# A change to a kernel

A Trainium2 kernel in Tile. Each change is traced through the code before it is run; then its result is given, and at the end why.

## The inputs

From the reference program:

~~~python
D_MODEL = 1024
BATCH = 1
SEQ = 512
DEPTH = 2
CHUNK = 64
QBLK = 128
POOL_WIDTH = D_MODEL
POOL_GROUPS = 4
POOL_GROUP = POOL_WIDTH // POOL_GROUPS
POOL_WINDOWS = (2, 4, 8, 16)
DIFF_QK_DIM = 128
DIFF_V_DIM = 2 * DIFF_QK_DIM
DIFF_HEADS = D_MODEL // DIFF_V_DIM
DIFF_QK_WIDTH = DIFF_HEADS * 2 * DIFF_QK_DIM
DIFF_V_WIDTH = DIFF_HEADS * DIFF_V_DIM
ROT_DIM = DIFF_QK_DIM // 4
ROPE_THETA = 500000.0
N_BRANCHES = 2
IN_WIDTH = POOL_WIDTH + 2 * DIFF_QK_WIDTH + DIFF_V_WIDTH + N_BRANCHES * D_MODEL
FFN_HIDDEN = -(-8 * D_MODEL // (3 * 256)) * 256
NORM_EPS = 1e-6
kernel_name = "hybrid_pool_diffattn_gated_block"
_drawn_inputs = setup_inputs
def setup_inputs(seed: int = 0) -> dict:
    key = jax.random.key(seed)
    ks = jax.random.split(key, 16)
    f32 = jnp.float32
    nrm = lambda k, shp, std: jax.random.normal(k, shp, f32) * std
    return {
        "x": jax.random.normal(ks[0], (BATCH, SEQ, D_MODEL), f32),
        "norm1_g": 1.0 + nrm(ks[1], (DEPTH, D_MODEL), 0.02),
        "w_in": nrm(ks[2], (DEPTH, D_MODEL, IN_WIDTH), D_MODEL ** -0.5),
        "q_norm_g": 1.0 + nrm(ks[3], (DEPTH, DIFF_QK_DIM), 0.02),
        "k_norm_g": 1.0 + nrm(ks[4], (DEPTH, DIFF_QK_DIM), 0.02),
        "lam_q1": nrm(ks[5], (DEPTH, DIFF_QK_DIM), 0.1),
        "lam_k1": nrm(ks[6], (DEPTH, DIFF_QK_DIM), 0.1),
        "lam_q2": nrm(ks[7], (DEPTH, DIFF_QK_DIM), 0.1),
        "lam_k2": nrm(ks[8], (DEPTH, DIFF_QK_DIM), 0.1),
        "subln_g": 1.0 + nrm(ks[9], (DEPTH, DIFF_V_DIM), 0.02),
        "pool_w": nrm(ks[10], (DEPTH, POOL_GROUPS, POOL_GROUP, POOL_GROUP), POOL_GROUP ** -0.5),
        "pool_scale": 1.0 + nrm(ks[11], (DEPTH, POOL_WIDTH), 0.02),
        "w_out": nrm(ks[12], (DEPTH, D_MODEL, D_MODEL), D_MODEL ** -0.5),
        "norm2_g": 1.0 + nrm(ks[13], (DEPTH, D_MODEL), 0.02),
        "w_ffn_in": nrm(ks[14], (DEPTH, D_MODEL, 2 * FFN_HIDDEN), D_MODEL ** -0.5),
        "w_ffn_out": nrm(ks[15], (DEPTH, FFN_HIDDEN, D_MODEL), FFN_HIDDEN ** -0.5),
    }
def setup_inputs(seed=0):
    import zlib
    import numpy as np
    out = dict(_drawn_inputs(seed))
    spreads = {}
    factors = {'q_norm_g': 6.743,
     'k_norm_g': 6.864,
     'lam_k2': 4.866,
     'subln_g': 5.255,
     'pool_scale': 4.975,
     'norm2_g': 3.154}
    for name, (base, spread) in spreads.items():
        noise = np.random.default_rng([zlib.crc32(name.encode()), seed]).standard_normal(out[name].shape)
        drawn = base * np.exp(spread * noise) if base else spread * noise
        out[name] = __import__('jax').numpy.asarray(drawn.astype(out[name].dtype))
    for name, factor in factors.items():
        out[name] = (out[name] * factor).astype(out[name].dtype)
    return out
~~~

## The kernel

This version passes the check below.

~~~python
import heapq
import math
from contextlib import ExitStack
import concourse.bass as bass
import concourse.tile as tile
from concourse import mybir
from concourse.masks import make_identity
from concourse._compat import with_exitstack
F32 = mybir.dt.float32
F32R = mybir.dt.float32r
BF16 = mybir.dt.bfloat16
AF = mybir.ActivationFunctionType
ALU = mybir.AluOpType
AX = mybir.AxisListType
PSUM = bass.MemoryType.PSUM
P = 128
D = 1024
S = 512
L = 2
NT = S // P
KD = D // P
QK = 128
VD = 256
CHUNK = 64
ROT = 32
HALF = ROT // 2
THETA = 500000.0
FF = 2816
EPS = 1e-6
WINDOWS = (2, 4, 8, 16)
MASKED = -3.0e38
RAWS, SPLITS = 7, 6
WARM = 11
ROUNDS = ((0, 8), (8, 16), (16, 22))
R_QG, R_LAM, R_SG = 0, 256, 768
ORDER = (3, 2, 1, 0)
HIDDEN_AT = {0: "u", 2: "m", 4: "pr", 6: "us", 8: "mj", 10: "u", 12: "m", 14: "pr", 16: "us", 18: "u", 20: "m"}
QK_WAIT, SCORE_WAIT, PROB_WAIT, AV_WAIT, NORM_WAIT, MERGE_WAIT = 20400, 33600, 25200, 11400, 15000, 15000
def weight_plan():
    plan = []
    def block(name, layer, cols, k0=0, k1=KD):
        for k in range(k0, k1, 2):
            plan.append((name, layer, k, 2, cols))
    def span(*parts):
        return [c for a, n in parts for c in range(a, a + n)]
    def qk(j):
        return span((1024 + 256 * j, 256), (2048 + 256 * j, 256))
    def vg(j):
        return span((3072 + 256 * j, 256), (5120 + 256 * j, 256))
    def ug(j):
        return span((256 * j, 256), (4096 + 256 * j, 256))
    for layer in range(L):
        def out(heads):
            for cb in range(2):
                for j in heads:
                    block("w_out", layer, span((512 * cb, 512)), 2 * j, 2 * j + 2)
        for i, j in enumerate(ORDER):
            block("w_in", layer, qk(j))
            if i >= 2:
                out(ORDER[i - 2:i - 1])
            block("w_in", layer, vg(j))
            if i:
                block("w_in", layer, ug(ORDER[i - 1]))
        block("w_in", layer, ug(ORDER[3]))
        out(ORDER[2:])
        def ffn_in(f, parts):
            cols = span((P * f, 256)), span((FF + P * f, 256))
            for k, up in parts:
                plan.append(("w_ffn_in", layer, k, 4, cols[up]))
        def ffn_out(f0, f1):
            for cb in range(2):
                block("w_ffn_out", layer, span((512 * cb, 512)), f0, f1)
        for part in ((0, 0), (4, 0)):
            for f in (0, 2):
                ffn_in(f, (part,))
        for r, (f0, f1) in enumerate(ROUNDS):
            for f in range(f0, f1, 2):
                ffn_in(f, ((0, 0), (0, 1), (4, 1), (4, 0))[1 if f < 4 else 0:3 if f < 4 else 4])
                if r and f == f0:
                    ffn_out(*ROUNDS[r - 1])
        ffn_out(*ROUNDS[-1])
    return plan
@with_exitstack
def trunk_kernel(
    ctx: ExitStack,
    tc: tile.TileContext,
    x: bass.AP,
    x_t: bass.AP,
    wts: bass.AP,
    pool_w: bass.AP,
    gains: bass.AP,
    rows: bass.AP,
    scales: bass.AP,
    tables: bass.AP,
    out: bass.AP,
):
    nc = tc.nc
    const = ctx.enter_context(tc.tile_pool(name="const", bufs=1))
    sb = ctx.enter_context(tc.tile_pool(name="sb", bufs=1))
    ps = ctx.enter_context(tc.tile_pool(name="ps", bufs=1, space=PSUM))
    def mm_ps():
        return ps.tile([P, 512], F32, name="mm", tag="mm", bufs=3)
    def s_ps():
        return ps.tile([P, 512], F32, name="sc", tag="sc", bufs=2)
    def tr_ps():
        return ps.tile([P, 512], F32, name="tr", tag="tr", bufs=2)
    oy = ps.tile([P, 2, VD], F32, name="oy", tag="oy")
    turns = [0]
    def o_ps():
        turns[0] += 1
        return oy[:, turns[0] % 2, :]
    const.tile([P, 32], F32, name="pad")
    ident = const.tile([P, P], F32, name="ident")
    tab = const.tile([P, 2 * NT * ROT + 4 * 16], F32, name="tab")
    stats = const.tile([P, 5, NT], F32, name="stats")
    mhalf = const.tile([P, 4], F32, name="mhalf")
    scale = const.tile([P, L * KD + KD], F32, name="scale")
    neglam = [const.tile([P, 1], F32, name=f"nl{i}") for i in range(L)]
    l2s = [const.tile([P, 2], F32, name=f"l2{i}") for i in range(L)]
    const.tile([P, 40], F32, name="pad2")
    cos_t = tab[:, :NT * ROT].rearrange("p (t r) -> p t r", t=NT)
    sin_t = tab[:, NT * ROT:2 * NT * ROT].rearrange("p (t r) -> p t r", t=NT)
    inv_t = tab[:, 2 * NT * ROT:].rearrange("p (j c) -> p j c", j=4)
    for tag, width, bufs in (("ss", 1, 4), ("r", 4, 4), ("ss4", 4, 4), ("st", 2, 4), ("mx", 2, 4), ("rc", 2, 4), ("sso", 1, 4),
                             ("head", 16, 2)):
        sb.tile([P, width], F32, name=tag, tag=tag, bufs=bufs)
    for tag in ("m1", "m2"):
        sb.tile([P, 4, ROT], F32, name=tag, tag=tag, bufs=2)
    res = [sb.tile([P, D], F32, name=f"res{t}", tag=f"res{t}") for t in range(NT)]
    lams = [sb.tile([P, 2, 2, QK], F32, name="lv", tag="up", bufs=2) for i in range(L)]
    sb.tile([P, 16 + S], F32, name="us", tag="us", bufs=2)
    def spread(row):
        return row.partition_broadcast(P)
    qkg, sg = {}, {}
    def head_gains(layer):
        g = sb.tile([P, 2 * QK + VD], F32, name="hg", tag=f"hg{layer}")
        qkg[layer], sg[layer] = g[:, :2 * QK], g[:, 2 * QK:]
        nc.sync.dma_start(qkg[layer], spread(rows[layer][R_QG:R_QG + 2 * QK]))
        nc.sync.dma_start(sg[layer], spread(rows[layer][R_SG:R_SG + VD]))
    def lambdas():
        for layer in range(L):
            lam_init = 0.8 - 0.6 * math.exp(-0.3 * layer)
            lv, nl = lams[layer], neglam[layer]
            lp = sb.tile([P, 2, QK], F32, name="lp", tag="qn", bufs=3)
            nc.vector.tensor_mul(lp, lv[:, :, 0, :], lv[:, :, 1, :])
            l2 = l2s[layer]
            nc.vector.tensor_reduce(l2, lp, axis=AX.X, op=ALU.add)
            nc.scalar.activation(l2, l2, AF.Exp)
            nc.vector.tensor_sub(nl, l2[:, 1:2], l2[:, 0:1])
            nc.vector.tensor_scalar_add(nl, nl, -lam_init)
    plan = weight_plan()
    at = [0]
    transfers = []
    def split(hi, lo, src):
        ins = nc.scalar.copy(hi, src)
        nc.vector.tensor_sub(lo, src, hi.bitcast(F32))
        return ins
    def split_half(hi, lo, src):
        nc.scalar.activation(hi, src, AF.Copy, scale=0.5)
        nc.vector.scalar_tensor_tensor(lo, src, 0.5, hi.bitcast(F32), op0=ALU.mult, op1=ALU.subtract)
    def piece(raw=None):
        i = at[0]
        at[0] += 1
        if raw is None:
            raw = sb.tile([P, 2, 512], F32, name="raw", tag="raw", bufs=RAWS)
        transfers.append(nc.sync.dma_start(raw.rearrange("p a b -> p (a b)"), wts[i]))
        hi = sb.tile([P, 2, 512], F32R, name="whi", tag="whi", bufs=SPLITS)
        lo = sb.tile([P, 2, 512], F32R, name="wlo", tag="wlo", bufs=SPLITS)
        split(hi, lo, raw)
        return [(hi[:, a, :], lo[:, a, :]) for a in range(2)]
    def loaded():
        i = at[0]
        at[0] += 1
        raw = sb.tile([P, 4, VD], F32, name="raw", tag="raw", bufs=RAWS)
        nc.sync.dma_start(raw.rearrange("p a b -> p (a b)"), wts[i])
        return i, raw
    def parts(src, piece_no=None):
        hi = sb.tile([P, 4, VD], F32R, name="whi", tag="whi", bufs=SPLITS)
        lo = sb.tile([P, 4, VD], F32R, name="wlo", tag="wlo", bufs=SPLITS)
        if piece_no is None:
            split(hi, lo, src)
        else:
            nc.scalar.copy(hi, src)
            nc.scalar.activation(lo, src, AF.Copy, scale=-1.0)
            nc.gpsimd.dma_start(lo.rearrange("p a b -> p (a b)"), wts[piece_no], accum_op=ALU.add)
        return hi, lo
    def wblock(n):
        return [pair for _ in range(n // 2) for pair in piece()]
    clock = [0]
    waiting = []
    count = [0]
    running = [False]
    def later(delay, what):
        heapq.heappush(waiting, (clock[0] + delay, count[0], what))
        count[0] += 1
    def run_due(done=None):
        if running[0]:
            return
        running[0] = True
        while waiting and (waiting[0][0] <= clock[0] if done is None else not done()):
            heapq.heappop(waiting)[2]()
        running[0] = False
        assert done is None or done()
    def product(acc, pairs):
        n = len(pairs)
        for i, ((ah, al), (bh, bl)) in enumerate(pairs):
            run_due()
            nc.tensor.matmul(acc, lhsT=ah, rhs=bh, start=i == 0, stop=False)
            nc.tensor.matmul(acc, lhsT=ah, rhs=bl, start=False, stop=False)
            nc.tensor.matmul(acc, lhsT=al, rhs=bh, start=False, stop=i == n - 1)
            clock[0] += 3 * acc.shape[-1]
    def pair_product(acc, a, b, start):
        for i in range(2):
            for k in range(4):
                run_due()
                ah, al = (x[:, k, i * P:(i + 1) * P] for x in a)
                bh, bl = (x[:, k, :] for x in b)
                nc.tensor.matmul(acc[:, i, :], lhsT=ah, rhs=bh, start=start and not i and not k, stop=False,
                                 skip_group_check=True)
                nc.tensor.matmul(acc[:, i, :], lhsT=ah, rhs=bl, start=False, stop=False, skip_group_check=True)
                last = nc.tensor.matmul(acc[:, i, :], lhsT=al, rhs=bh, start=False, stop=i == 1 and k == 3,
                                        skip_group_check=True)
                clock[0] += 3 * acc.shape[-1]
        return last
    def transpose(dst, src):
        nc.tensor.transpose(dst, src, ident)
        clock[0] += 2 * P
    def rsqrt_mean(ss, n, width, times=(1.0,), eps=None):
        r = sb.tile([P, width], F32, name="r", tag="r", bufs=4)
        part = width // len(times)
        for i, f in enumerate(times):
            cs = slice(i * part, (i + 1) * part)
            e = EPS / (f * f) if eps is None else eps[i]
            nc.vector.tensor_scalar(r[:, cs], ss[:, cs], 1.0 / (n * f * f), e, op0=ALU.mult, op1=ALU.add)
        nc.gpsimd.tensor_tensor(r, r, mhalf[:, :width], op=ALU.pow)
        return r
    def small(name, width=1):
        return sb.tile([P, width], F32, name=name, tag=name, bufs=4)
    ready = set()
    def need(*keys):
        run_due(lambda: all(k in ready for k in keys))
    def gain_row(i):
        g = [sb.tile([P, 512], F32, name="g", tag="tb", bufs=2) for _ in range(2)]
        for h in range(2):
            nc.sync.dma_start(g[h], spread(gains[i][h * 512:(h + 1) * 512]))
        return g
    def normed(key, t, xh, xl, g, into=None):
        xs = sb.tile([P, D], F32, name="xs", tag="mj", bufs=2)
        ss = small("ss")
        nc.scalar.activation(xs, res[t], AF.Square, accum_out=ss)
        r = rsqrt_mean(ss, D, 1)
        for half in range(2):
            cs = slice(half * 512, (half + 1) * 512)
            nc.vector.scalar_tensor_tensor(xs[:, cs], res[t][:, cs], r, g[half], op0=ALU.mult, op1=ALU.mult)
        def turn():
            tvs = []
            for half in range(2):
                tp = tr_ps()
                for i in range(4):
                    k = half * 4 + i
                    transpose(tp[:, i * P:(i + 1) * P], xs[:, k * P:(k + 1) * P])
                tv = tp.rearrange("p (k c) -> p k c", k=4)
                tvs.append(tv)
                if into is None:
                    ks = slice(half * 4, half * 4 + 4)
                    copied = split(xh[:, ks, t * P:(t + 1) * P], xl[:, ks, t * P:(t + 1) * P], tv)
            if into is not None:
                copied = into(t, tvs)
            ready.add((key, t))
            return copied
        later(NORM_WAIT, turn)
    class Quarters:
        def __init__(self):
            four = [sb.tile([P, 4, 4, VD], F32R, name="xq" + p, tag="x" + p) for p in "hl"]
            two = [sb.tile([P, 2, 4, VD], F32R, name="xr" + p, tag="qk", bufs=2) for p in "hl"]
            one = [sb.tile([P, 4, VD], F32R, name="xt" + p, tag="v", bufs=2) for p in "hl"]
            self.b11, self.b21, self.b22, self.t1 = ([x[:, i] for x in four] for i in range(4))
            self.t2, self.t3 = ([x[:, i] for x in two] for i in range(2))
            self.t4 = one
            self.raw = {}
        def put(self, t, tvs):
            cs = slice(t % 2 * P, (t % 2 + 1) * P)
            def out(to, src):
                return split(to[0][:, :, cs], to[1][:, :, cs], src)
            if t < 2:
                for half, to in ((0, self.b11), (1, self.b21)):
                    raw = sb.tile([P, 4, P], F32, name="xw", tag=f"pr{half}", bufs=2)
                    nc.scalar.copy(raw, tvs[half])
                    self.raw[t, half] = raw
                    last = out(to, raw)
                return last
            r11, r21 = self.raw[t - 2, 0], self.raw[t - 2, 1]
            def temp(tag, bufs):
                return sb.tile([P, 4, P], F32, name="xd", tag=tag, bufs=bufs)
            t1, t2, t3, t4 = temp("us", 2), temp("us", 2), temp("ta", 2), temp("ta", 2)
            nc.vector.tensor_sub(t1, tvs[0], r11)
            nc.vector.tensor_sub(t2, tvs[1], t1)
            out(self.t2, t2)
            out(self.t1, t1)
            b22 = temp("up", 2)
            nc.scalar.copy(b22, tvs[1])
            nc.vector.tensor_sub(t3, b22, tvs[0])
            out(self.b22, b22)
            out(self.t3, t3)
            nc.vector.tensor_sub(t4, r21, t2)
            return out(self.t4, t4)
    def new_xT():
        xh = sb.tile([P, KD, S], F32R, name="xh", tag="xh")
        xl = sb.tile([P, KD, S], F32R, name="xl", tag="xl")
        return xh, xl
    def pair(name, tag, n):
        return [sb.tile([P, n, S], F32R, name=name + part, tag=tag, bufs=2) for part in "hl"]
    def rotate(qn, t):
        ca = cos_t[:, t, :].unsqueeze(1).broadcast_to([P, 4, ROT])
        m1 = sb.tile([P, 4, ROT], F32, name="m1", tag="m1", bufs=2)
        m2 = sb.tile([P, 4, ROT], F32, name="m2", tag="m2", bufs=2)
        nc.vector.tensor_mul(m1, qn[:, :, :ROT], ca)
        for a in range(2):
            sa = sin_t[:, t, a * HALF:(a + 1) * HALF].unsqueeze(1).broadcast_to([P, 4, HALF])
            b = (1 - a) * HALF
            nc.vector.tensor_mul(m2[:, :, a * HALF:(a + 1) * HALF], qn[:, :, b:b + HALF], sa)
        nc.vector.tensor_add(qn[:, :, :ROT], m1, m2)
    def token(t):
        return slice(t * P, (t + 1) * P)
    nc.scalar.dma_start(scale, scales)
    cold = sb.tile([P, 512], BF16, name="cold", tag="mt", bufs=3)
    nc.vector.memset(cold, 0.0)
    loaded_table = sb.tile([P, 1], F32, name="table", tag="sso", bufs=4)
    nc.scalar.activation(loaded_table, cold[:, :1], AF.Square)
    make_identity(nc, ident)
    nc.gpsimd.memset(mhalf, -0.5)
    warm = mm_ps()
    for _ in range(WARM):
        nc.tensor.matmul(warm, lhsT=cold[:, :P], rhs=cold, start=True, stop=True)
    xh, xl = new_xT()
    wraws = [sb.tile([P, 4, 512], F32, name="raw4", tag="qk", bufs=2) for _ in range(2)]
    first_acc = [tr_ps(), tr_ps(), s_ps(), s_ps()]
    squares = []
    ones = sb.tile([P, P], F32, name="ones", tag="mt", bufs=3)
    nc.vector.memset(ones, 1.0)
    def token_stats():
        sq = sb.tile([P, S], F32, name="sq2", tag="ta", bufs=2)
        nc.vector.tensor_add(sq, squares[0][:, 0, :], squares[0][:, 1, :])
        ss = mm_ps()[:, :NT]
        for t in range(NT):
            nc.tensor.matmul(ss[:, t:t + 1], lhsT=sq[:, token(t)], rhs=ones[:, :1], start=True, stop=True)
        nc.vector.tensor_scalar(stats[:, 0, :], ss, 1.0 / D, EPS, op0=ALU.mult, op1=ALU.add)
        nc.vector.tensor_scalar_mul(stats[:, 3, :], stats[:, 0, :], EPS * QK)
        nc.vector.tensor_scalar_mul(stats[:, 4, :], stats[:, 0, :], EPS)
        nc.gpsimd.tensor_tensor(stats[:, 1, :], stats[:, 0, :], mhalf, op=ALU.pow)
        nc.vector.tensor_scalar_mul(stats[:, 2, :], stats[:, 1, :], 0.5)
    def first_step(i):
        xr = sb.tile([P, 2, S], F32, name="xr", tag="raw", bufs=RAWS)
        wr = wraws[i // 2][:, i % 2 * 2:(i % 2 + 1) * 2, :]
        hi = sb.tile([P, 2, 512], F32R, name="whi", tag="whi", bufs=SPLITS)
        lo = sb.tile([P, 2, 512], F32R, name="wlo", tag="wlo", bufs=SPLITS)
        assert at[0] == i
        at[0] += 1
        for ks in ((slice(0, 1), slice(1, 2)) if not i else (slice(0, 2),)):
            nc.sync.dma_start(xr[:, ks, :], x_t[i].rearrange("p (a s) -> p a s", a=2)[:, ks, :])
            nc.sync.dma_start(wr[:, ks, :], wts[i].rearrange("p (a s) -> p a s", a=2)[:, ks, :])
        for ks in ((slice(0, 1), slice(1, 2)) if not i else (slice(0, 2),)):
            split(hi[:, ks, :], lo[:, ks, :], wr[:, ks, :])
            for a in range(ks.start, ks.stop):
                k = 2 * i + a
                g = scale[:, L * KD + k:L * KD + k + 1]
                if k:
                    nc.scalar.activation(xh[:, k, :], xr[:, a, :], AF.Copy, scale=g)
                else:
                    nc.vector.tensor_scalar_mul(xh[:, k, :], xr[:, a, :], g)
                nc.vector.scalar_tensor_tensor(xl[:, k, :], xr[:, a, :], g, xh[:, k, :].bitcast(F32), op0=ALU.mult, op1=ALU.subtract)
        sq = sb.tile([P, 2, S], F32, name="sq", tag="mj", bufs=2)
        nc.scalar.activation(sq, xr, AF.Square)
        if i:
            nc.vector.tensor_add(squares[0], squares[0], sq)
        else:
            squares.append(sq)
        return [(2 * i + a, hi[:, a, :], lo[:, a, :]) for a in range(2)]
    def first_products(t, steps):
        for k, wh, wl in steps:
            ah, al = xh[:, k, token(t)], xl[:, k, token(t)]
            nc.tensor.matmul(first_acc[t], lhsT=ah, rhs=wh, start=not k, stop=False)
            nc.tensor.matmul(first_acc[t], lhsT=al, rhs=wh, start=False, stop=False)
            nc.tensor.matmul(first_acc[t], lhsT=ah, rhs=wl, start=False, stop=k == KD - 1)
            clock[0] += 3 * 512
    steps = [first_step(i) for i in range(KD // 2)]
    for step in steps[0] + steps[1]:
        for t in range(NT):
            first_products(t, [step])
    nc.sync.dma_start(tab, tables)
    head_gains(0)
    ready.update(("x0", t) for t in range(NT))
    rms_row = sb.tile([P, S], F32, name="rr", tag="hg1")
    def spread_rms():
        diag = sb.tile([P, S], F32, name="diag", tag="ta", bufs=2)
        for t in range(NT):
            nc.vector.tensor_scalar_mul(diag[:, token(t)], ident, stats[:, 1, t:t + 1])
        row = mm_ps()
        nc.tensor.matmul(row, lhsT=ones, rhs=diag, start=True, stop=True)
        clock[0] += 4 * S
        nc.scalar.copy(rms_row, row)
    later(2 * QK_WAIT, spread_rms)
    for layer in range(L):
        lam_init = 0.8 - 0.6 * math.exp(-0.3 * layer)
        if layer:
            head_gains(layer)
        def x_tok(t):
            return [(xh[:, k, token(t)], xl[:, k, token(t)]) for k in range(KD)]
        def x_all(t0=0, t1=NT):
            return [(xh[:, k, t0 * P:t1 * P], xl[:, k, t0 * P:t1 * P]) for k in range(KD)]
        def cut(pairs, c0, c1):
            return [(h[:, c0:c1], l[:, c0:c1]) for h, l in pairs]
        def attention(j, before, then):
            if before is not None:
                need(*((layer, before, "s", t) for t in range(NT)))
            qh, ql = pair("q", "qk", 4)
            mj = sb.tile([P, 2, S], F32, name="mj", tag="mj", bufs=2)
            def v_at(v, t):
                return v[:, t // 2, t % 2 * VD:(t % 2 + 1) * VD]
            def turn(t, qn):
                tp = tr_ps()
                for h in range(4):
                    transpose(tp[:, h * P:(h + 1) * P], qn[:, h, :])
                split(qh[:, :, token(t)], ql[:, :, token(t)], tp.rearrange("p (h c) -> p h c", h=4))
                later(SCORE_WAIT, lambda: scores(t))
            def scores(t):
                width = (t + 1) * P
                prob = []
                st = small("st", 2)
                mx = small("mx", 2)
                for c in range(2):
                    sc = s_ps()
                    product(sc[:, :width], [(
                        (qh[:, c, token(t)], ql[:, c, token(t)]), (qh[:, 2 + c, :width], ql[:, 2 + c, :width]))])
                    nc.vector.memset(sc[:CHUNK, width - CHUNK:width], MASKED)
                    nc.vector.tensor_reduce(mx[:, c:c + 1], sc[:, :width], axis=AX.X, op=ALU.max, negate=True)
                    pr = sb.tile([P, S], F32, name="pr", tag=f"pr{c}", bufs=2)
                    nc.scalar.activation(pr[:, :width], sc[:, :width], AF.Exp, bias=mx[:, c:c + 1], accum_out=st[:, c:c + 1])
                    prob.append(pr[:, :width])
                rc = small("rc", 2)
                nc.vector.reciprocal(rc, st)
                nc.vector.tensor_mul(rc[:, 1:2], rc[:, 1:2], neglam[layer])
                nc.vector.tensor_scalar_mul(prob[1], prob[1], rc[:, 1:2])
                nc.vector.scalar_tensor_tensor(prob[0], prob[0], rc[:, 0:1], prob[1], op0=ALU.mult, op1=ALU.add)
                later(PROB_WAIT, lambda: turn_prob(t, prob[0]))
                ready.add((layer, j, "s", t))
            def turn_prob(t, pr):
                tp = tr_ps()
                for k in range(t + 1):
                    transpose(tp[:, token(k)], pr[:, token(k)])
                ah = sb.tile([P, S], F32R, name="ah", tag="ah")
                al = sb.tile([P, S], F32R, name="al", tag="al")
                width = (t + 1) * P
                split(ah[:, :width], al[:, :width], tp[:, :width])
                later(AV_WAIT, lambda: weighted(t, ah, al))
            def weighted(t, ah, al):
                if (layer, j, "v", t) not in ready:
                    later(2400, lambda: weighted(t, ah, al))
                    return
                o = o_ps()
                product(o, [((ah[:, token(k)], al[:, token(k)]), (v_at(vh, k), v_at(vl, k))) for k in range(t + 1)])
                ss = small("sso")
                m = sb.tile([P, VD], F32, name="mt", tag="mt", bufs=3)
                nc.scalar.activation(m, o, AF.Square, accum_out=ss)
                r = rsqrt_mean(ss, VD, 1, (1.0 - lam_init,))
                nc.vector.scalar_tensor_tensor(m, o, r, sg[layer], op0=ALU.mult, op1=ALU.mult)
                nc.vector.scalar_tensor_tensor(m, tb[t // 2][:, t % 2, :], 1.0, m, op0=ALU.add, op1=ALU.mult)
                ready.add((layer, j, "o", t))
                later(MERGE_WAIT, lambda: turn_out(t, m))
            def turn_out(t, m):
                tp = tr_ps()
                for a in range(2):
                    transpose(tp[:, a * P:(a + 1) * P], m[:, a * P:(a + 1) * P])
                nc.scalar.copy(mj[:, :, token(t)], tp[:, :VD].rearrange("p (a c) -> p a c", a=2))
                ready.add((layer, j, "mj", t))
            at_start = not layer and j == ORDER[0]
            if not at_start:
                w = wblock(KD)
            for t in range(NT):
                if at_start:
                    acc = first_acc[t]
                    first_products(t, steps[2] + steps[3])
                    if not t:
                        token_stats()
                else:
                    need((f"x{layer}", t))
                    acc = mm_ps()
                    product(acc, list(zip(x_tok(t), w)))
                qn = sb.tile([P, 4, QK], F32, name="qn", tag="qn", bufs=3)
                ss = small("ss4", 4)
                for h in range(4):
                    nc.scalar.activation(qn[:, h, :], acc[:, h * QK:(h + 1) * QK], AF.Square, accum_out=ss[:, h:h + 1])
                r = rsqrt_mean(ss, QK, 4, (QK ** -0.5, 1.0), None if layer else [stats[:, i, t:t + 1] for i in (3, 4)])
                for h in range(4):
                    g = qkg[layer][:, h // 2 * QK:(h // 2 + 1) * QK]
                    nc.vector.scalar_tensor_tensor(
                        qn[:, h, :], acc[:, h * QK:(h + 1) * QK], r[:, h:h + 1], g, op0=ALU.mult, op1=ALU.mult)
                rotate(qn, t)
                later(15000 + 6500 * t if at_start else QK_WAIT, lambda t=t, qn=qn: turn(t, qn))
                if not t and then is not None:
                    then()
            if before is not None:
                need(*((layer, before, "o", t) for t in range(NT)))
            vh, vl = pair("v", "v", 2)
            tb = [sb.tile([P, 2, VD], F32, name="tb", tag="tb", bufs=2) for _ in range(2)]
            w = wblock(KD)
            if at_start:
                with tc.issue_after(transfers[-1].ins):
                    for i in range(L):
                        nc.sync.dma_start(lams[i].rearrange("p a b c -> p (a b c)"), spread(rows[i][R_LAM:R_LAM + 4 * QK]))
                    for t in range(NT):
                        nc.sync.dma_start(res[t], x[token(t), :])
                lambdas()
            for t in range(NT):
                acc = mm_ps()
                product(acc, list(zip(x_tok(t), w)))
                if layer:
                    split(v_at(vh, t), v_at(vl, t), acc[:, :VD])
                else:
                    rms = stats[:, 1, t:t + 1]
                    nc.scalar.activation(v_at(vh, t), acc[:, :VD], AF.Copy, scale=rms)
                    nc.vector.scalar_tensor_tensor(
                        v_at(vl, t), acc[:, :VD], rms, v_at(vh, t).bitcast(F32), op0=ALU.mult, op1=ALU.subtract)
                nc.scalar.activation(tb[t // 2][:, t % 2, :], acc[:, VD:], AF.Tanh, scale=0.5 if layer else stats[:, 2, t:t + 1])
                ready.add((layer, j, "v", t))
            return mj
        def pool_weights(j):
            raw = sb.tile([P, 2, VD], F32, name="pwr", tag="raw", bufs=RAWS)
            nc.scalar.dma_start(raw.rearrange("p a b -> p (a b)"), pool_w[layer, j])
            hi = sb.tile([P, 2, VD], F32R, name="pwh", tag="pwh")
            lo = sb.tile([P, 2, VD], F32R, name="pwl", tag="pwl")
            split(hi, lo, raw)
            return [(hi[:, a, :], lo[:, a, :]) for a in range(2)]
        def windowed(j, c, acc, uh, ul):
            window = WINDOWS[j]
            up = sb.tile([P, 16 + S], F32, name="up", tag="up", bufs=2)
            nc.vector.memset(up[:, :16], 0.0)
            if layer:
                nc.scalar.copy(up[:, 16:], acc)
            else:
                nc.vector.tensor_mul(up[:, 16:], acc, rms_row)
            prev, step, n = up, 1, 0
            while step < window:
                cur = sb.tile([P, 16 + S], F32, name="us", tag="us", bufs=2)
                nc.vector.memset(cur[:, :16], 0.0)
                nc.vector.tensor_add(cur[:, 16:], prev[:, 16:], prev[:, 16 - step:16 + S - step])
                prev, step, n = cur, step * 2, n + 1
            head = sb.tile([P, 16], F32, name="head", tag="head", bufs=2)
            nc.vector.tensor_mul(head, prev[:, 16:32], inv_t[:, j, :])
            nc.vector.scalar_tensor_tensor(
                prev[:, 32:], prev[:, 32:], 1.0 / window, up[:, 32:], op0=ALU.mult, op1=ALU.subtract)
            nc.vector.tensor_sub(prev[:, 16:32], head, up[:, 16:32])
            split(uh[:, c, :], ul[:, c, :], prev[:, 16:])
        def merged(j, mj, mh, ml):
            w = wblock(KD)
            pw = pool_weights(j)
            uh, ul = pair("u", "u", 2)
            for c in range(2):
                acc = mm_ps()
                product(acc, list(zip(cut(w, c * P, (c + 1) * P), x_all())))
                windowed(j, c, acc, uh, ul)
            gates = []
            for c in range(2):
                acc = mm_ps()
                product(acc, list(zip(cut(w, VD + c * P, VD + (c + 1) * P), x_all())))
                ta = sb.tile([P, S], F32, name="ta", tag="ta", bufs=2)
                if layer:
                    nc.scalar.activation(ta, acc, AF.Tanh, scale=0.5)
                else:
                    nc.vector.tensor_mul(ta, acc, rms_row)
                    nc.scalar.activation(ta, ta, AF.Tanh, scale=0.5)
                gates.append(ta)
            need(*((layer, j, "mj", t) for t in range(NT)))
            for c in range(2):
                y = mm_ps()
                product(y, list(zip(cut(pw, c * P, (c + 1) * P), [(uh[:, a, :], ul[:, a, :]) for a in range(2)])))
                ta = gates[c]
                k = KD * layer + 2 * j + c
                nc.vector.scalar_tensor_tensor(ta, ta, 1.0, y, op0=ALU.add, op1=ALU.mult)
                nc.vector.scalar_tensor_tensor(ta, ta, scale[:, k:k + 1], mj[:, c, :], op0=ALU.mult, op1=ALU.add)
                split_half(mh[:, c, :], ml[:, c, :], ta)
        def add_out(pairs, t, cb, parts=1, store=False):
            n = 512 // parts
            for i in range(parts):
                here = mm_ps()[:, :n]
                product(here, [(a, (b[0][:, i * n:(i + 1) * n], b[1][:, i * n:(i + 1) * n])) for a, b in pairs])
                cs = slice(cb * 512 + i * n, cb * 512 + (i + 1) * n)
                nc.vector.tensor_add(res[t][:, cs], here, res[t][:, cs])
                if store:
                    nc.sync.dma_start(out[token(t), cs], res[t][:, cs])
        hidden = {}
        def swiglu(to, h, gate, up):
            th = sb.tile([P, 2, VD], F32, name="th", tag="tb", bufs=2)
            nc.scalar.activation(th, gate, AF.Tanh, scale=0.5)
            nc.vector.scalar_tensor_tensor(th, th, 1.0, gate, op0=ALU.add, op1=ALU.mult)
            nc.vector.scalar_tensor_tensor(th, th, 0.5, up, op0=ALU.mult, op1=ALU.mult)
            cs = slice(h * VD, (h + 1) * VD)
            for i in range(2):
                split(to[i][0][:, cs], to[i][1][:, cs], th[:, i, :])
        def hidden_pair(f0):
            tag = HIDDEN_AT[f0]
            if tag in ("u", "m", "mj"):
                hh, hl = (sb.tile([P, 2, S], F32R, name="f" + part, tag=tag, bufs=2) for part in "hl")
                return [(hh[:, i, :], hl[:, i, :]) for i in range(2)]
            tags = (("pr0", 2), ("pr1", 2)) if tag == "pr" else (("up", 2), ("us", 2))
            out = []
            for tg, bufs in tags:
                out.append([sb.tile([P, S], F32R, name="f" + part, tag=tg, bufs=bufs) for part in "hl"])
            return out
        class Ffn:
            def __init__(self, f0):
                self.f0 = f0
                self.sets = {}
            def gate_raw(self, k):
                if k:
                    self.n12, self.r12 = loaded()
                else:
                    self.n11, self.r11 = loaded()
            def gate(self, k, piece_no=None):
                self.sets[1 + k] = parts(self.r12 if k else self.r11, piece_no)
            def sums(self, a12=False):
                _, r21 = loaded()
                n22, r22 = loaded()
                if a12:
                    self.gate_raw(1)
                s1 = sb.tile([P, 4, VD], F32, name="ws", tag="raw", bufs=RAWS)
                if a12:
                    self.gate(0, self.n11)
                nc.vector.tensor_add(s1, r21, r22)
                nc.vector.tensor_sub(r21, self.r11, r21)
                nc.vector.tensor_sub(self.r11, s1, self.r11)
                self.sets[6] = parts(self.r11)
                if not a12:
                    self.sets[4] = parts(r22, n22)
                self.sets[5] = parts(s1)
                if a12:
                    self.gate(1, self.n12)
                else:
                    self.sets[7] = parts(r21)
                nc.vector.tensor_sub(self.r12, self.r12, self.r11)
                if a12:
                    self.sets[7] = parts(r21)
                self.sets[3] = parts(self.r12)
                if a12:
                    self.sets[4] = parts(r22, n22)
                self.to = hidden_pair(self.f0)
                for i in range(2):
                    hidden[self.f0 + i] = self.to[i]
            def temp(self, tag, bufs=1):
                return sb.tile([P, 2, VD], F32, name="c" + tag, tag=tag, bufs=bufs)
            def p(self, n, acc, start=True):
                q = quarters[-1]
                x = {1: q.b11, 2: q.b21, 3: q.b22, 4: q.t4, 5: q.t1, 6: q.t2, 7: q.t3}[n]
                return pair_product(acc, self.sets[n], x, start)
            def first(self):
                self.a = s_ps().rearrange("p (i c) -> p i c", i=2)
                self.p(1, self.a)
                self.x1 = self.temp("qn", 3)
                nc.scalar.copy(self.x1, self.a)
            def second(self):
                self.p(2, self.a, False)
            def rest(self, second=False):
                b, c = (mm_ps().rearrange("p (i c) -> p i c", i=2) for _ in range(2))
                self.p(6, b)
                x2 = self.temp("qn", 3)
                nc.vector.tensor_add(x2, b, self.x1)
                self.p(5, c)
                p5 = self.temp("ah")
                nc.scalar.copy(p5, c)
                if second:
                    self.second()
                self.p(7, b, False)
                x3 = self.temp("ta", 2)
                nc.vector.tensor_add(x3, b, self.x1)
                third = self.p(3, c, False)
                c22 = self.temp("pwl")
                nc.vector.tensor_add(c22, x3, p5)
                c12 = self.temp("al")
                nc.vector.tensor_add(c12, c, x2)
                swiglu(self.to, 1, c12, c22)
                d = tr_ps().rearrange("p (i c) -> p i c", i=2)
                with tc.issue_after(third.ins):
                    self.p(4, d)
                c21 = self.temp("pwh")
                nc.vector.tensor_add(c21, d, x3)
                swiglu(self.to, 0, self.a, c21)
        quarters, early = [], []
        def project_out(heads, last):
            w = [wblock(2 * len(heads)) for cb in range(2)]
            if last:
                quarters.append(Quarters())
                g = gain_row(2 * layer + 1)
                early.extend(Ffn(f0) for f0 in (0, 2))
                for f in early:
                    f.gate_raw(0)
                for f in early:
                    f.gate_raw(1)
                for f in early:
                    f.gate(0, f.n11)
                for f in early:
                    f.gate(1)
            for t in range(NT):
                for cb in range(2):
                    add_out([((ms[j][0][:, a, token(t)], ms[j][1][:, a, token(t)]), w[cb][2 * i + a])
                             for i, j in enumerate(heads) for a in range(2)], t, cb)
                if last:
                    normed(f"h{layer}", t, None, None, g, quarters[-1].put)
        ms, mjs = {}, {}
        def mix(i):
            j = ORDER[i]
            if i == 2:
                need(*((layer, ORDER[3], "s", t) for t in range(NT)))
                ms[j] = pair("m", "qk", 4)
            else:
                ms[j] = pair("m", "m", 2)
            merged(j, mjs[j], *ms[j])
        for i, j in enumerate(ORDER):
            then = (lambda: project_out(ORDER[i - 2:i - 1], False)) if i >= 2 else None
            mjs[j] = attention(j, ORDER[i - 1] if i else None, then)
            if i:
                mix(i - 1)
        mix(3)
        project_out(ORDER[2:], True)
        def ffn_in(f0):
            x = Ffn(f0)
            x.gate_raw(0)
            x.sums(True)
            x.first()
            x.rest(True)
        def ffn_start():
            need(*((f"h{layer}", t) for t in range(2)))
            for x in early:
                x.first()
            for x in early:
                x.second()
            need(*((f"h{layer}", t) for t in range(2, 4)))
            for x in early:
                x.sums()
            for x in early:
                x.rest()
        def ffn_out(f0, f1, last):
            nonlocal xh, xl
            for cb in range(2):
                w = wblock(f1 - f0)
                if last and cb and layer + 1 < L:
                    xh, xl = new_xT()
                    g = gain_row(2 * layer + 2)
                for t in range(NT):
                    end = last and layer == L - 1
                    add_out([((hidden[f][0][:, token(t)], hidden[f][1][:, token(t)]), w[f - f0]) for f in range(f0, f1)],
                            t, cb, 2 if end and cb and t == NT - 1 else 1, end)
                    if last and cb and not end:
                        normed(f"x{layer + 1}", t, xh, xl, g)
        for r, (f0, f1) in enumerate(ROUNDS):
            for f in range(f0, f1, 2):
                if f >= 4:
                    ffn_in(f)
                elif not f:
                    ffn_start()
                if r and f == f0:
                    ffn_out(*ROUNDS[r - 1], False)
        ffn_out(*ROUNDS[-1], True)
    assert at[0] == len(plan) and not waiting
def constants():
    import numpy as np
    f = np.float32
    pos = np.arange(S, dtype=f)
    inv_freq = np.power(f(THETA), -np.arange(0, ROT, 2, dtype=f) / f(ROT)).astype(f)
    ang = pos[:, None] * inv_freq[None, :]
    cos, sin = np.cos(ang).astype(f), np.sin(ang).astype(f)
    def by_token(a):
        return a.reshape(NT, P, ROT).transpose(1, 0, 2).reshape(P, NT * ROT)
    a = by_token(np.concatenate([cos, cos], 1))
    b = by_token(np.concatenate([-sin, sin], 1))
    c = np.stack([f(1) / np.minimum(np.arange(16, dtype=f) + f(1), f(w)) for w in WINDOWS])
    c = np.broadcast_to(c.reshape(1, -1), (P, 64))
    return np.ascontiguousarray(np.concatenate([a, b, c], 1).astype(f))
def kernel(**inputs):
    import numpy as np
    import concourse.bacc as bacc
    from concourse.bass_utils import run_bass_kernel_spmd
    given = {k: np.asarray(v) for k, v in inputs.items()}
    plan = weight_plan()
    wts = np.empty((len(plan), P, 2, 512), np.float32)
    for i, (name, layer, k, n, cols) in enumerate(plan):
        part = given[name][layer][k * P:(k + n) * P, cols]
        wts[i] = part.reshape(n, P, len(cols)).transpose(1, 0, 2).reshape(P, 2, 512)
    pool_w = given["pool_w"].reshape(L, 4, 2, P, VD).transpose(0, 1, 3, 2, 4)
    gains = np.stack([given["norm1_g"], given["norm2_g"]], 1).reshape(L * 2, D)
    rows = np.concatenate(
        [given[n] for n in ("q_norm_g", "k_norm_g", "lam_q1", "lam_k1", "lam_q2", "lam_k2", "subln_g")], 1)
    arrays = {
        "in_x": given["x"].reshape(S, D),
        "in_x_t": given["x"].reshape(S, KD // 2, 2, P).transpose(1, 3, 2, 0).reshape(KD // 2, P, 2 * S),
        "in_wts": wts.reshape(len(plan), P, 1024),
        "in_pool_w": pool_w.reshape(L, 4, P, 2 * VD),
        "in_gains": gains,
        "in_rows": rows,
        "in_scales": np.concatenate([given["pool_scale"].reshape(L * KD, P), given["norm1_g"][0].reshape(KD, P)]).T,
        "in_tables": constants(),
    }
    arrays = {k: np.ascontiguousarray(v) for k, v in arrays.items()}
    nc = bacc.Bacc("TRN2", target_bir_lowering=False, num_devices=1, dynamic_dma_scratch_size=1024)
    args = [nc.dram_tensor(k, v.shape, mybir.dt.from_np(v.dtype), kind="ExternalInput").ap() for k, v in arrays.items()]
    args.append(nc.dram_tensor("out_0", (S, D), F32, kind="ExternalOutput").ap())
    with tile.TileContext(nc) as tc:
        trunk_kernel(tc, *args)
    r = run_bass_kernel_spmd(nc, [arrays], core_ids=[0])
    return r.results[0]["out_0"].reshape(1, S, D)
~~~

## The check

Each version is built for the chip and then run in the instruction-level simulator with its race detector on. The run must end, and the outputs must be finite and agree with the reference within bounds. A version can fail by a data race, a semaphore race, a deadlock, NaN or inf, wrong values, a read of memory that it has not written, or a refusal by the build. The simulator fills memory that was never written with NaN and refuses most reads of bytes that still belong to an earlier tile. Tile gives a tile its slot at its first write; tiles of one tag take their slots in the order in which the code first writes them, while other ready work may be reordered; a deadlock over slots is found when the kernel is built.

## Change 1, to the kernel above

~~~diff
--- before.py
+++ after.py
@@ -151,9 +151,11 @@
     plan = weight_plan()
     at = [0]
     transfers = []
+    last_hi, last_lo = [], []
+    first_v = []
     def split(hi, lo, src):
         ins = nc.scalar.copy(hi, src)
-        nc.vector.tensor_sub(lo, src, hi.bitcast(F32))
+        last_lo[:] = [nc.vector.tensor_sub(lo, src, hi.bitcast(F32))]
         return ins
     def split_half(hi, lo, src):
         nc.scalar.activation(hi, src, AF.Copy, scale=0.5)
@@ -166,7 +168,7 @@
         transfers.append(nc.sync.dma_start(raw.rearrange("p a b -> p (a b)"), wts[i]))
         hi = sb.tile([P, 2, 512], F32R, name="whi", tag="whi", bufs=SPLITS)
         lo = sb.tile([P, 2, 512], F32R, name="wlo", tag="wlo", bufs=SPLITS)
-        split(hi, lo, raw)
+        last_hi[:] = [split(hi, lo, raw)]
         return [(hi[:, a, :], lo[:, a, :]) for a in range(2)]
     def loaded():
         i = at[0]
@@ -399,7 +401,7 @@
         nc.tensor.matmul(row, lhsT=ones, rhs=diag, start=True, stop=True)
         clock[0] += 4 * S
         nc.scalar.copy(rms_row, row)
-    later(2 * QK_WAIT, spread_rms)
+    later(4 * QK_WAIT, spread_rms)
     for layer in range(L):
         lam_init = 0.8 - 0.6 * math.exp(-0.3 * layer)
         if layer:
@@ -421,7 +423,11 @@
                 tp = tr_ps()
                 for h in range(4):
                     transpose(tp[:, h * P:(h + 1) * P], qn[:, h, :])
-                split(qh[:, :, token(t)], ql[:, :, token(t)], tp.rearrange("p (h c) -> p h c", h=4))
+                with ExitStack() as behind:
+                    if at_start and t:
+                        for ins in first_v:
+                            behind.enter_context(tc.issue_after(ins))
+                    split(qh[:, :, token(t)], ql[:, :, token(t)], tp.rearrange("p (h c) -> p h c", h=4))
                 later(SCORE_WAIT, lambda: scores(t))
             def scores(t):
                 width = (t + 1) * P
@@ -474,8 +480,9 @@
                 nc.scalar.copy(mj[:, :, token(t)], tp[:, :VD].rearrange("p (a c) -> p a c", a=2))
                 ready.add((layer, j, "mj", t))
             at_start = not layer and j == ORDER[0]
-            if not at_start:
-                w = wblock(KD)
+            w = wblock(KD)
+            if at_start:
+                first_v.extend(i.ins for i in last_hi + last_lo)
             for t in range(NT):
                 if at_start:
                     acc = first_acc[t]
@@ -503,14 +510,14 @@
                 need(*((layer, before, "o", t) for t in range(NT)))
             vh, vl = pair("v", "v", 2)
             tb = [sb.tile([P, 2, VD], F32, name="tb", tag="tb", bufs=2) for _ in range(2)]
-            w = wblock(KD)
-            if at_start:
+            if not at_start:
+                w = wblock(KD)
+            else:
                 with tc.issue_after(transfers[-1].ins):
                     for i in range(L):
                         nc.sync.dma_start(lams[i].rearrange("p a b c -> p (a b c)"), spread(rows[i][R_LAM:R_LAM + 4 * QK]))
                     for t in range(NT):
                         nc.sync.dma_start(res[t], x[token(t), :])
-                lambdas()
             for t in range(NT):
                 acc = mm_ps()
                 product(acc, list(zip(x_tok(t), w)))
@@ -523,6 +530,8 @@
                         v_at(vl, t), acc[:, :VD], rms, v_at(vh, t).bitcast(F32), op0=ALU.mult, op1=ALU.subtract)
                 nc.scalar.activation(tb[t // 2][:, t % 2, :], acc[:, VD:], AF.Tanh, scale=0.5 if layer else stats[:, 2, t:t + 1])
                 ready.add((layer, j, "v", t))
+                if at_start and t == 1:
+                    lambdas()
             return mj
         def pool_weights(j):
             raw = sb.tile([P, 2, VD], F32, name="pwr", tag="raw", bufs=RAWS)
~~~

### Trace

1. The hunks, in the diff's order.
 - New Python lists `last_hi`, `last_lo`, `first_v`; `split` now records its VectorE subtract.
 - `piece` records the ScalarE copy of its split.
 - `spread_rms` is put off from `2 * QK_WAIT` to `4 * QK_WAIT`; it touches `diag` (tag `ta`), `row` (tag `mm`), `ones` (tag `mt`) and `rms_row` (tag `hg1`).
 - `turn` puts its split inside `tc.issue_after` for each entry of `first_v`, when `at_start and t`.
 - `w = wblock(KD)` comes before the q loop for every attention; at the start it is the v/gate block. Tags `raw`, `whi`, `wlo`.
 - The second `wblock` runs only when not at the start.
 - `lambdas()` moves to after the v step `t == 1`; tag `qn`, tiles `lams`, `l2s`, `neglam`.

2. Does `wblock` still fetch the right pieces? `first_step` asserts `at[0] == i` for i = 0..3 and leaves `at[0]` at 4. The plan lists `qk(3)` as pieces 0..3 and `vg(3)` as 4..7. The moved call takes 4..7, and the q loop at the start uses `steps` rather than `w`, so `w` reaches the v loop intact. Attention 2 and later call `wblock` once before the q loop and once after, in plan order. The total count is unchanged, so the closing assert on `at[0]` holds.

3. Slots for the early pieces. `raw` has 7: `xr` 0..3 hold slots 0..3, pieces 4..6 take 4..6, and piece 7 takes slot 0. The readers of `xr` 0 are the copies, subtracts and Square of `first_step(0)`, all written earlier. `whi` and `wlo` have 6 each: steps hold 0..3, pieces 4 and 5 take 4 and 5, piece 6 takes slot 0 and piece 7 slot 1. Are `steps[0]` and `steps[1]` already consumed? The loop `for step in steps[0] + steps[1]` issues all four tokens' products before the attention starts. `steps[2]` and `steps[3]`, read later in the q loop, sit in slots 2 and 3, which no early piece needs. The next taker is attention 2's `wblock`, written after those reads. No circle forms.

4. The edges in `turn`. `first_v` holds `.ins` of the copy and subtract of piece 7: `last_hi` is set by `piece`, and `last_lo` by that same split, the latest one executed. `turn` reads `at_start` as a closure variable, assigned before any turn is pushed or run. Could an edge close a cycle? The copy of turns 1..3 goes behind piece 7's copy on ScalarE, and the subtract behind piece 7's subtract on VectorE. Piece 7 waits on its DMA, on `xr` 0 readers and on products of `steps[1]`; none depends on a turn. A late split can hold a `tr` slot: turn 3 needs turn 1's slot back, but piece 7 needs nothing from `tr`, so PE waits and goes on. Each edge joins instructions of one engine and adds to, without replacing, the tracked data dependencies. The two nested blocks name different engines.

5. The event clock. Before attention, 4 k-steps over 4 tokens at 1536 give 24576. In the q loop each token adds 6144: turn 0 is due at 30720 + 15000 = 45720, turn 1 at 36864 + 21500 = 58364, turn 2 at 43008 + 28000 = 71008, turn 3 at 49152 + 34500 = 83652. The v loop starts at 49152. Turn 0 runs at once (clock 50176, scores(0) due at 83776). Turn 1 runs at 59392 within t = 0, which ends at 63488. Turn 2 runs at 71168 within t = 1, which ends at 76800.

6. Is `neglam` written before it is read? The reader is `nc.vector.tensor_mul(rc[:, 1:2], rc[:, 1:2], neglam[layer])` in `scores`. The earliest is scores(0) at 83776, while `lambdas()` is traced at 76800, after v step 1. Nothing pops events ahead of the clock in between: only `need` does, and the first attention has `before` None and no `need`. The write is traced first, for both layers. `lams` is loaded by the DMAs written before the v loop, so `lp` reads filled bytes.

7. The `qn` tag with 3 slots. First writes are qn0, qn1, qn2, qn3, lp0, lp1, then attention 2. qn3 needs qn0 released by turn 0, whose transposes need `tr` slot 0 back from `first_acc[0]`, whose last reader is in q step 0. lp0 takes slot 1 after turn 1, and lp1 takes slot 2 after turn 2; both turns are traced before `lambdas()`. The next `qn` is first written, in the trace, after turn 3, due at 83652 in v step 2. The order of claimants is the same, and each release precedes its claim in the trace.

8. The later `spread_rms`: due at 24576 + 81600 = 106176. Who reads `rms_row`? `windowed` and the gates in `merged` of layer 0, first in `mix(0)`, after attention 2. The v loop ends at 102400 plus the scores already run: scores(0) adds 768 and scores(1), due at 60416 + 33600 = 94016, adds 1536, about 104704. Attention 2 begins with `need` on all four scores; scores(3) is pushed with 33600 after turn 3, past 117000. The heap pops in due order, so `spread_rms` comes out before it. `rms_row` is therefore written well before `mix(0)`.

9. Does the delay let another tile claim `ones`? Tag `mt` has 3 slots: `cold` 0, `ones` 1, then the `m` tiles of `weighted` take 2, 0, 1. The third `m` needs `ones` released, and its last reader is the `spread_rms` matmul. The first turn_prob is due near 84544 + 25200 = 109744, and weighted comes 11400 later. Both are past 106176, so the read of `ones` is traced before any `m` is written. `diag` takes `ta` slot 1 after `sq2`; the gate tiles come later. `row` takes one of three `mm` banks and is freed by the scalar copy. `hg1` is taken over by layer 1's gains only after layer 0's reads.

10. Operands and values. No instruction has a new operand; `lambdas`, `split` and `spread_rms` compute the same numbers, with `stats[:, 1, :]` written in q step 0. The Trainium skill says that a same-engine read after write is not made safe by program order (VectorE page); the reads here still carry Tile's own dependencies, as the new edges only add order. No tile is new, so space does not grow.

11. Weighing. No step ended in a fault. The riskiest new access is the read of `neglam` in scores(0) at 83776, against `lambdas()` at 76800; the margin of 6976 is fixed at build time. The second is `ones` in slot 1 of `mt`, closed by 106176 < 109744. What remains is unseen behaviour of nested `issue_after`. The forecast is a pass.

Verdict before the run: it passes the check (chance of passing: 90 in 100).

### Result

The version passed the check.

## Why change 1 passed

A near version read memory that it had not written, or went out of bounds:

~~~text
RuntimeError: Attempt to read data for sbuf tensor nl0_71 (id: 11) accessed memory that's uninitialized
~~~

From that version to this one:

~~~diff
--- before.py
+++ after.py
@@ -481,6 +481,7 @@
                 ready.add((layer, j, "mj", t))
             at_start = not layer and j == ORDER[0]
-            if not at_start:
-                w = wblock(KD)
+            w = wblock(KD)
+            if at_start:
+                first_v.extend(i.ins for i in last_hi + last_lo)
             for t in range(NT):
                 if at_start:
@@ -510,7 +511,7 @@
             vh, vl = pair("v", "v", 2)
             tb = [sb.tile([P, 2, VD], F32, name="tb", tag="tb", bufs=2) for _ in range(2)]
-            w = wblock(KD)
-            if at_start:
-                first_v.extend(i.ins for i in last_hi + last_lo)
+            if not at_start:
+                w = wblock(KD)
+            else:
                 with tc.issue_after(transfers[-1].ins):
                     for i in range(L):
@@ -530,6 +531,6 @@
                 nc.scalar.activation(tb[t // 2][:, t % 2, :], acc[:, VD:], AF.Tanh, scale=0.5 if layer else stats[:, 2, t:t + 1])
                 ready.add((layer, j, "v", t))
-            if at_start:
-                lambdas()
+                if at_start and t == 1:
+                    lambdas()
             return mj
         def pool_weights(j):
~~~

The change could most easily have broken at `neglam`. `lambdas()` writes it, and outside `lambdas()` its only reader is the `nc.vector.tensor_mul(rc[:, 1:2], rc[:, 1:2], neglam[layer])` line in `scores`.

`scores` is not called in textual order. The `product` of a v step calls `run_due()`, which pops whatever the clock has made due. `first_products` never does, so turn 0 runs at the start of the v loop (49152) and scores(0) falls due at 50176 + 33600 = 83776. Steps t = 0 and t = 1 end at 63488 and 76800; step t = 2 pops turn 3 and then scores(0) at 84480. `if at_start and t == 1:` therefore emits the write before the first read. The unchanged kernel called `lambdas()` before the v loop.

The near version called it after the loop, which ends at 104704, so scores(0) and scores(1) were already emitted. Its message names `nl0_71`, that is `neglam[0]`, as uninitialized; the reader is not named, and is likely that `tensor_mul` of scores(0). The rule comes from the code and the message: an access emitted before the write has no producer to depend on, so it reads unwritten bytes.

The trace in hindsight. Step 6 decided it, with step 5's clock, and both recount exactly: 76800 for the write, 83776 for the due time of the first reader. One number and one statement are false. Step 9 says "The first turn_prob is due near 84544 + 25200 = 109744". Turn 3, due at 83652, is popped first at 84480 and adds 1024; scores(0) adds 768, so the clock is 86272 and the due time 111472. The conclusion stands, since 106176 is still earlier; step 11 repeats the number. Step 7 says that "each release precedes its claim in the trace", which is false for qn3: its first write is traced in q step 3, while turn 0, which releases its slot, is traced only at the start of the v loop. That order is the same in the unchanged kernel, and turn 0 does not depend on qn3, so no circle forms; for lp0, lp1 and the next `qn` the statement holds. The doubt left in step 11 about nested `issue_after` is settled for the simulator by the pass; the chip was not run.

To carry over. When a producer is moved later in a kernel whose consumers are popped from a clocked queue inside `product`, compute the emission point of the first consumer and check that the write is emitted before it.
